# A change to a kernel

A Trainium2 kernel in raw Bass. Each change is traced through the code before it is run; then its result is given, and at the end why.

## The inputs

From the reference program:

~~~python
D_MODEL = 1024
BATCH = 1
SEQ = 512
DEPTH = 1
HEAD_DIM = D_MODEL // 16
RET_HEADS = 8
NSA_HEADS = 8
NSA_KV_GROUPS = 2
HEADS_PER_GROUP = NSA_HEADS // NSA_KV_GROUPS
RET_WIDTH = RET_HEADS * HEAD_DIM
NSA_WIDTH = NSA_HEADS * HEAD_DIM
MIX_WIDTH = RET_WIDTH + NSA_WIDTH
KV_WIDTH = NSA_KV_GROUPS * HEAD_DIM
RET_CHUNK = 128
RET_ROPE_BASE = 10000.0
NSA_ROPE_BASE = 500000.0
ROPE_DIM = HEAD_DIM // 4
CMP_BLOCK = 32
CMP_STRIDE = 16
CMP_HIDDEN = 256
SLC_BLOCK = 64
SLC_TOPK = 16
WINDOW = 512
NSA_QBLK = 64
NEG = -1e30
BIG = 1e9
EPS = 1e-6
SPLITS = (RET_WIDTH, RET_WIDTH, RET_WIDTH, RET_WIDTH, NSA_WIDTH, 6 * KV_WIDTH, 3 * NSA_HEADS, NSA_WIDTH)
PROJ_WIDTH = sum(SPLITS)
MLA_HEADS = 8
QK_NOPE = 64
QK_ROPE = 32
QK_HEAD = QK_NOPE + QK_ROPE
V_HEAD = 64
Q_LORA = 256
KV_LORA = 128
ROPE_THETA = 10000.0
Q_BLOCK = 128
RWKV_HEADS = 8
RWKV_HEAD = 64
RWKV_DIM = RWKV_HEADS * RWKV_HEAD
DECAY_LORA = 64
AAA_LORA = 64
GATE_LORA = 128
GN_EPS = 64e-5
PEER_HEADS = 8
TOPK = 16
def setup_inputs(seed=0):
    out = dict(first_inputs(seed))
    for name, value in second_inputs(seed + 1).items():
        if name != "x":
            out[name + "_2"] = value
    return out
def setup_inputs(seed=0):
    import zlib
    import numpy as np
    out = dict(_drawn_inputs(seed))
    spreads = {}
    factors = {'g_post': 3.475,
     'cmp_pe_k': 8.0,
     'cmp_w1_k': 3.345,
     'cmp_w2_k': 3.394,
     'cmp_pe_v': 8.0,
     'norm_mix_2': 5.172,
     'q_a_norm_2': 64.0,
     'w_uq_2': 19.383,
     'kv_a_norm_2': 64.0,
     'q_norm_2': 64.0,
     'k_norm_2': 64.0,
     'w_decay_up_2': 64.0,
     'w_aaa_up_2': 3.54,
     'aaa_base_2': 5.076,
     'k_k_2': 64.0,
     'k_a_2': 7.406,
     'r_k_2': 4.053,
     'ln_x_w_2': 64.0,
     'ln_x_b_2': 200.0,
     'norm_ffn_2': 37.6,
     'w_ukv_2': 4.844,
     'w_o_mla_2': 4.837,
     'decay_base_2': 8.0,
     'w_query_2': 8.0,
     'sub_keys1_2': 8.0,
     'sub_keys2_2': 8.0,
     'expert_down_2': 8.0,
     'expert_up_2': 8.0}
    for name, (base, spread) in spreads.items():
        noise = np.random.default_rng([zlib.crc32(name.encode()), seed]).standard_normal(out[name].shape)
        drawn = base * np.exp(spread * noise) if base else spread * noise
        out[name] = __import__('jax').numpy.asarray(drawn.astype(out[name].dtype))
    for name, factor in factors.items():
        out[name] = (out[name] * factor).astype(out[name].dtype)
    return out
~~~

## The kernel

This version passes the check below. Parts that the changes do not touch are left out, as marked.

~~~python
from contextlib import ExitStack
import numpy as np
import concourse.bass as bass
from concourse import mybir
F32 = mybir.dt.float32
F32R = mybir.dt.float32r
BF16 = mybir.dt.bfloat16
I32 = mybir.dt.int32
U32 = mybir.dt.uint32
ALU = mybir.AluOpType
ACT = mybir.ActivationFunctionType
AXX = mybir.AxisListType.X
ADD, SUB, MUL, MAX, MIN, EQ, POW = (ALU.add, ALU.subtract, ALU.mult, ALU.max, ALU.min, ALU.is_equal, ALU.pow)
P = 128
NT = 4
D = 1024
NJ = 8
H = 8
PW1 = 3864
PW2 = 4256
RW = 1792
NE = 16384
NU = NE // 512
NE_ = 16
# ... lines 25 to 59 left out
    def lev(l):
        b = 1 << (l - 1)
        t, s = i[:, None], i[None, :]
        return ((t // (2 * b) == s // (2 * b)) & (t // b % 2 == 1) & (s // b % 2 == 0)).astype(f)
# ... lines 64 to 66 left out
    c2 = np.ascontiguousarray(np.concatenate([e[k].astype(f) for k in C2], axis=1), f)
    return cst, c1, c2
CST = {"ident": 128, "caus": 128, "iota": 128, "bd": 128, "inv": 56, "nhalf": 32}
C1 = {"dec": 1024, "zeta": 8, "xi": 8, "cd": 512, "cneg": 128, "cmul": 128, "hsel": 4}
C2 = {"tri": 128, "mm": 256, "m1": 128, "mt": 768, "sel": 2}
class Queue:
    def __init__(self, sem):
        self.sem, self.n, self.items, self.seen = sem, 0, [], {}
    @property
    def t(self):
        return (self.sem, self.n)
    def wait(self, *toks):
        for sem, n in toks:
            if self.seen.get(id(sem), 0) < n:
                self.seen[id(sem)] = n
                self.items.append(lambda e, sem=sem, n=n: e.wait_ge(sem, n))
    def do(self, fn, *toks, inc=True):
        self.wait(*toks)
        if inc:
            self.n += 1
            self.items.append(lambda e: fn(e).then_inc(self.sem, 1))
        else:
            self.items.append(fn)
        return (self.sem, self.n)
    def dma(self, line, out, in_, *toks, **kw):
        self.wait(*toks)
        line[1] += 16
        self.items.append(lambda e: e.dma_start(out, in_, **kw).then_inc(line[0], 16))
        return (line[0], line[1])
    def emit(self, e):
        for f in self.items:
            f(e)
class Ring:
    def __init__(self, n):
        self.free, self.i = [[] for _ in range(n)], 0
    def take(self):
        k = self.i % len(self.free)
        self.i += 1
        toks, self.free[k] = self.free[k], None
        assert toks is not None, "buffer taken before it was given back"
        return k, toks
    def give(self, k, *toks):
        self.free[k] = list(toks)
class Space:
    def __init__(self, ap, base, size):
        self.ap, self.at, self.end = ap, base, base + size
    def get(self, *shape):
        n = int(np.prod(shape))
        assert self.at + n <= self.end, (self.at, n, self.end)
        v = self.ap[:, self.at:self.at + n]
        self.at += n
        if len(shape) == 1:
            return v
        names = "abcd"[:len(shape)]
        return v.rearrange(f"p ({' '.join(names)}) -> p {' '.join(names)}",
                           **{names[k]: shape[k] for k in range(len(shape))})
    def fork(self, n):
        assert self.at + n <= self.end
        s = Space(self.ap, self.at, n)
        self.at += n
        return s
    def rest(self):
        return Space(self.ap, self.at, self.end - self.at)
def bx(ap, axis, shape):
    return ap.unsqueeze(axis).to_broadcast(list(shape))
def build(nc, A, out, tap=None, stop=None):
    ctx = ExitStack()
    with ctx:
        def sem(name):
            return ctx.enter_context(nc.semaphore(name))
        def line(name):
            return [sem(name), 0]
        PE, V, S, G, SP = [Queue(sem(n)) for n in ("pe", "dve", "act", "pool", "sp")]
        QS = (PE, V, S, G)
        alln = 53208
        NCST = sum(CST.values())
        nlow = 19816
        nph = alln - nlow
# ... lines 145 to 148 left out
        with nc.sbuf_tensor("low", [P, nlow], F32) as low, nc.sbuf_tensor("high", [P, nph], F32) as high:
            pass
        rpiece = {a: ctx.enter_context(nc.sbuf_tensor(f"r{a}", [P, b - a], F32R)) for a, b in zip(cuts, cuts[1:])}
        def rview(at, *shape):
            return Space(rpiece[at][:, :], 0, int(np.prod(shape))).get(*shape)
        root = Space(low[:, :], 0, nlow)
        cst = root.get(NCST)
        C = {}
# ... lines 157 to 164 left out
        hT = root.get(NJ, 512)
# ... lines 166 to 169 left out
        trig = root.get(9, 2, 32)
        NW = 3
# ... lines 172 to 177 left out
        hTl = rview(hT_at, NJ, 512)
        wlo = [rview(wslot_at + 4096 * i, 4096) for i in range(NW)]
        hTh = rview(hi_at, NJ, 512)
        whi = [rview(hi_at + 4096 * (i + 1), 4096) for i in range(2)]
        banks = [ctx.enter_context(nc.psum_tensor(f"ps{i}", [P, 512], F32)) for i in range(8)]
        ps, po = Ring(6), Ring(2)
        class Bank:
            def __init__(self, ring=ps):
                self.ring = ring
                self.k, self.w = ring.take()
                self.ap = banks[self.k + (0 if ring is ps else 6)][:, :]
            def v(self, n, m, parts=P):
                return self.ap[0:parts, 0:n * m].rearrange("p (a b) -> p a b", a=n)
            def give(self, *toks):
                self.ring.give(self.k, *toks)
        lines = iter([line(f"d{i}") for i in range(40)])
        ldone = []
        def load(out_, in_, *toks, q=SP, ln=None):
            return q.dma(ln or next(lines), out_, in_, *toks)
        def wload(*pairs):
            k, w = wring.take()
            for view, src in pairs:
                t = SP.dma(wline[k], view(wslot[k]), src, *w)
            return k, t
        def wblock(src, n):
            k, t = wload((lambda s: s[:, 0:NJ * n].rearrange("p (j n) -> p j n", j=NJ),
                          src.rearrange("(j p) n -> p j n", p=P)))
            return k, t, wslot[k][:, 0:NJ * n].rearrange("p (j n) -> p j n", j=NJ)
        def dbg(name, ap, *toks):
            if tap is not None:
                dst = tap(name, ap)
                t = load(dst, ap, *toks, ln=line("t_" + name))
                ldone.append(t)
                for q in QS:
                    q.wait(t)
        def barrier():
            toks = [q.t for q in QS]
            for q in QS:
                q.wait(*[t for t in toks if t[0] is not q.sem])
                q.wait(q.t)
            return toks
        def pow_nhalf(ap, n, *toks):
            return G.do(lambda e: e.tensor_tensor(ap, ap, nhalf[:, 0:n], POW), *toks)
        def tt(q, out_, a, b, op, *toks):
            return q.do(lambda e: e.tensor_tensor(out_, a, b, op), *toks)
        def ts(q, out_, a, s1, s2, op0, op1, *toks):
            if op1 is None:
                return q.do(lambda e: e.tensor_scalar(out_, a, s1, None, op0), *toks)
            return q.do(lambda e: e.tensor_scalar(out_, a, s1, s2, op0, op1), *toks)
        def stt(out_, a, s, b, op0, op1, *toks):
            return V.do(lambda e: e.scalar_tensor_tensor(out=out_, in0=a, scalar=s, in1=b, op0=op0, op1=op1), *toks)
        def red(out_, a, op, *toks, negate=None):
            return V.do(lambda e: e.tensor_reduce(out_, a, AXX, op, negate=negate), *toks)
        def act(out_, a, f, *toks, **kw):
            return S.do(lambda e: e.activation(out_, a, f, **kw), *toks)
        def cp(q, out_, a, *toks):
            if q is S:
                return act(out_, a, ACT.Copy, *toks)
            return q.do(lambda e: e.tensor_copy(out_, a), *toks)
        def mm(out_, l, r, start, stop, *toks, inc=False):
            return PE.do(lambda e: e.matmul(out_, l, r, start=start, stop=stop), *toks, inc=inc)
        def tr(out_, in_, *toks, inc=False):
            n = in_.shape[0]
            return PE.do(lambda e: e.transpose(out_, in_, ident[0:n, 0:n]), *toks, inc=inc)
# ... lines 242 to 301 left out
        side = []
        side_every = [1, 0]
        def fill():
            side_every[1] += 1
            if side and side_every[1] % side_every[0] == 0:
                side.pop(0)()
        def drain_side():
            while side:
                side.pop(0)()
        accr = Ring(2)
        def mod_pieces(src, which, cc, half, accs, finish):
            st_ = {}
            def sums(js):
# ... lines 315 to 329 left out
            def close():
                ka, _ = st_["a"]
                b = Bank()
                PE.wait(st_["t"], *b.w)
                finish(b, accs[ka])
                accr.give(ka, PE.t)
            return [lambda: sums((0, 1, 2, 3)), lambda: sums((4, 5, 6, 7)), close]
        def mod_cols(src, which, base, cc, half, accs):
            def finish(b, acc):
                for n in range(4):
                    mm(b.ap[:, n:n + 1], acc[:, n * P:(n + 1) * P], nhalf[:, 0:1], True, True, inc=(n == 3))
                ts(V, colm[:, base + 4 * half:base + 4 * half + 4], b.ap[:, 0:4], -2.0, None, MUL, None, PE.t)
                b.give(V.t)
            return mod_pieces(src, which, cc, half, accs, finish)
        def mod_row(src, which, dst, cc, half, accs, mulrow=None):
            def finish(b, acc):
                mm(b.ap, ones, acc, True, True, t_ones, inc=True)
                d_ = dst[:, half * 512:half * 512 + 512]
                tt(V, d_, b.ap, d_, ADD, PE.t, t_rows)
                b.give(V.t)
                if mulrow is not None:
                    tt(V, d_, d_, mulrow[:, half * 512:half * 512 + 512], MUL, V.t)
            return mod_pieces(src, which, cc, half, accs, finish)
        def finish_cols(base, bcol, bat, gp):
            sh, sc = colm[:, base:base + 8], colm[:, base + 8:base + 16]
            tt(V, sh, sh, bcol[:, bat:bat + 8], ADD, V.t, t_cols)
            tt(V, sc, sc, bcol[:, bat + 8:bat + 16], ADD, V.t)
            return stt(sc, sc, 1.0, gp, ADD, MUL, V.t)
        def normalised(xt, ready, spare, after=()):
# ... lines 359 to 372 left out
        def make_hT(xt, ready, base, tcol, spare, after=(), xd=None):
# ... lines 374 to 400 left out
        bt = barrier()
# ... lines 402 to 420 left out
        KT = ph.get(2, 2, 512)
# ... lines 422 to 430 left out
        def proj(w, n, t_, b, c0=0):
            for j in range(NJ):
                mm(b.ap[:, 0:n], hT[:, j, t_ * P:(t_ + 1) * P], w[:, j, c0:c0 + n], j == 0, j == NJ - 1,
                   inc=(j == NJ - 1))
            return PE.t
        tring = Ring(3)
        def turn(src_tok, src, dst_of, evac, *w):
            b = Bank()
            PE.wait(src_tok, *b.w)
            for p in range(4):
                tr(b.ap[:, p * P:(p + 1) * P], src[:, p * P:(p + 1) * P], inc=(p == 3))
            cp(evac, dst_of, b.v(4, P), PE.t, *w)
            b.give(evac.t)
            return PE.t, evac.t
# ... lines 445 to 475 left out
        rring = Ring(2)
        def after_proj_rot(which):
            k, t, w = wblock(A["w_in"][:, which * 512:which * 512 + 512], 512)
            PE.wait(t, *hready, t_cst)
# ... lines 480 to 510 left out
        for t_ in range(NT):
# ... lines 512 to 517 left out
        def silu2(w, off, tk_list):
            for t_ in range(NT):
                b = Bank()
                PE.wait(*b.w)
                tk = proj(w, 512, t_, b)
                k2, w2 = tring.take()
                act(tmp[:, k2, :], b.ap, ACT.Tanh, tk, *w2, scale=0.5)
                r = stt(mix[:, t_, off:off + 512], tmp[:, k2, :], 1.0, b.ap, ADD, MUL, S.t)
                b.give(r)
                tring.give(k2, r)
                tk_list.append(r)
            return tk
# ... lines 530 to 535 left out
        R = ph.get(4, P)
# ... lines 537 to 540 left out
        h3 = lambda ap: ap.rearrange("p (h d) -> p h d", h=H)
# ... lines 542 to 615 left out
        for t_ in range(NT):
# ... lines 617 to 634 left out
        kb, tb, wb = wblock(A["w_in"][:, 3072:3352], 280)
# ... lines 636 to 639 left out
        for t_ in range(NT):
# ... lines 641 to 691 left out
        bt = barrier()
# ... lines 693 to 701 left out
        ht = a1.get(256)
        ring3 = [(a1.get(512), a1.get(512)) for _ in range(3)]
# ... lines 704 to 716 left out
        for x, nm in enumerate(("cmp_w1_k", "cmp_w1_v")):
# ... lines 718 to 763 left out
        class Attention:
            def __init__(self, bufs):
                self.bufs, self.pr, self.tr_, self.a, self.b, self.i = bufs, Ring(3), Ring(3), [], [], 0
            def feed(self, t_, q, k, v, out_, sum_, nmx, scale=1.0, ready=(), done=None):
                n = (t_ + 1) * P
                b = Bank()
                PE.wait(*b.w, *ready)
                mm(b.ap[:, 0:n], q, k, True, False)
                mm(b.ap[:, t_ * P:n], identb, cmaskb, False, True, inc=True)
                kx, wx = self.pr.take()
                Pb = self.bufs[kx][0]
                red(nmx, b.ap[:, 0:n], MAX, PE.t, negate=True)
                if scale != 1.0:
                    ts(V, nmx, nmx, scale, None, MUL, None, V.t)
                act(Pb[:, 0:n], b.ap[:, 0:n], ACT.Exp, V.t, *wx, bias=nmx, scale=scale, accum_out=sum_)
                b.give(S.t)
                self.a.append((t_, kx, S.t, v, out_, done))
                self.step(2, 1)
            def step(self, na, nb):
                fill()
                if len(self.a) > na:
                    self.turn()
                if len(self.b) > nb:
                    self.product()
            def flush(self):
                while self.a or self.b:
                    self.step(0, 1 if self.a else 0)
# ... lines 791 to 804 left out
            def product(self):
                t_, ky, tc, v, out_, done = self.b.pop(0)
                PE.wait(tc)
                for kb in range(t_ + 1):
                    mm(out_, self.bufs[ky][1][:, kb * P:(kb + 1) * P], v(kb), kb == 0, kb == t_, inc=(kb == t_))
                self.tr_.give(ky, PE.t)
                if done:
                    done()
# ... lines 813 to 821 left out
        for which, base in ((0, 16), (1, 24), (3, 32), (4, 40)):
            for half in range(2):
                side += mod_cols(A["w_ada_2"], which, base, 1, half, accs)
        for which, dst in ((2, gt1_2), (5, gt2_2)):
# ... lines 826 to 829 left out
        side_every[0] = 1
        pipe = Attention(ring3)
# ... lines 832 to 836 left out
        def compressed(t_, stage):
# ... lines 838 to 876 left out
            if stage == 3:
                ob = Bank()
                PE.wait(cst_["t"], t_vc, *ob.w)
                for g in range(2):
                    mm(ob.ap[:, g * 256:g * 256 + 256], pt8[:, g], vcbd[:, g].rearrange("p a d -> p (a d)"), True,
                       True, inc=(g == 1))
                attd[t_] = tt(V, h3(att[:, t_, :]), ob.v(H, 64), bx(sv[:, 8:16], 2, (P, H, 64)), MUL, cst_["g"], PE.t)
                ob.give(V.t)
        def weigh(t_, kind, ob):
            kS, sv = cst_[t_]
            o_ = 16 + 24 * kind
# ... lines 888 to 902 left out
        for t_ in range(NT):
            sl = slice(t_ * P, (t_ + 1) * P)
            n = (t_ + 1) * P
            for kind in range(2):
                ob = Bank(po)
                PE.wait(*ob.w)
                o_ = 16 + 24 * kind
                sv = cst_[t_][1]
# ... lines 911 to 927 left out
        def transpose_into_hT(src, n, toks):
            for j in range(n):
                b = Bank()
                PE.wait(*b.w, *toks)
                for t_ in range(NT):
                    tr(b.ap[:, t_ * P:(t_ + 1) * P], src[:, t_, j * P:(j + 1) * P], inc=(t_ == NT - 1))
                q = V if j % 2 else S
                cp(q, hT[:, j, :], b.ap, PE.t, t_h1)
                b.give(q.t)
            return (S.t, V.t)
# ... lines 938 to 942 left out
        for t_ in range(NT):
# ... lines 944 to 957 left out
        for t_ in range(NT):
# ... lines 959 to 961 left out
        hready = make_hT(xt, (t_x1,), 16, t_col2, (mix, sm[:, 0, :]), (V.t, t_h2))
        dbg("h2T", hT, *hready)
        bt = barrier()
        for q in QS:
            q.wait(t_xsp)
        if stop in ("b1", "ret"):
            return finish(nc, ctx, (PE, V, S, G, SP), ldone)
        ph = whole.rest()
        omla = ph.get(NT, 512)
        m2 = ph.rest()
        nrm = m2.get(2, 96)
        qan = m2.get(4)
        ln3 = next(lines)
        load(nrm[:, 0, :], A["q_norm_2"].partition_broadcast(P), *bt, t_xsp, q=G, ln=ln3)
        load(nrm[:, 1, :], A["k_norm_2"].partition_broadcast(P), q=G, ln=ln3)
        load(qan[:, 0:2], A["q_a_norm_2"], q=G, ln=ln3)
        t_nrm = load(qan[:, 2:3], A["kv_a_norm_2"], q=G, ln=ln3)
        mqT = m2.get(H, 512)
        mkT = m2.get(H, 512)
        mv = m2.get(NT, 512)
        lat = m2.get(NT, 416)
        lT = m2.get(3, 512)
        qk = m2.get(2, 2, H, 96)
        sq = m2.get(2, H, 96)
        mst = m2.get(NT, 64)
        ring3 = [(m2.get(512), m2.get(512)) for _ in range(3)]
        tmp = m2.get(3, 512)
        pst = m2.get(2, 512)
        tring = Ring(3)
        psr = Ring(2)
        k, t, w = wblock(A["w_in_2"][:, 0:416], 416)
        PE.wait(t, *hready)
        for t_ in range(NT):
            b = Bank()
            PE.wait(*b.w)
# ... lines 997 to 1000 left out
        psd = A["ps"]
        zrow = m2.get(RW // 16)
        G.do(lambda e: e.memset(zrow, 0.0))
        ln4 = [next(lines) for _ in range(3)]
        t_ps = [(x[0], 0) for x in ln4]
        t_ps[2] = load(psd[0:1, :].rearrange("a (p n) -> (a p) n", p=16), zrow[0:16, :], G.t, q=S, ln=ln4[2])
        pw = [None]
        side_every[0] = 1
        for blk, (c0, n) in enumerate(((416, 512), (928, 512), (1440, 512), (1952, 256))):
            def job(t_, c0=c0, n=n):
# ... lines 1011 to 1027 left out
        for t_ in range(NT):
# ... lines 1029 to 1039 left out
        for t_ in range(NT):
# ... lines 1041 to 1044 left out
        for _ in range(4):
            fill()
        for t_ in range(NT):
# ... lines 1048 to 1065 left out
        t_mq = []
        for t_ in range(NT):
# ... lines 1068 to 1104 left out
            cp(G, k_[:, :, 64:96], bx(lat[:, t_, 384:416], 1, (P, H, 32)), t_kr)
            r = rope_part(q_[:, :, 64:96], H, 16, trig[:, 5 + t_, 0, 0:16], trig[:, 5 + t_, 1, 0:16], tq)
            if t_ == 0:
                fill()
                fill()
            fill()
            for which, src, dst in ((0, q_, mqT), (1, k_, mkT)):
                for n in range(2):
                    b = Bank()
                    PE.wait(*b.w, r, tk_)
                    for hh in range(4):
                        tr(b.ap[0:96, hh * P:(hh + 1) * P], src[:, 4 * n + hh, :], inc=(hh == 3))
                    cp(S, dst[0:96, 4 * n:4 * n + 4, sl], b.v(4, P, 96), PE.t)
                    b.give(S.t)
            qkr.give(kx, PE.t)
            t_mq.append((S.t, V.t))
        wring.give(k, PE.t)
        drain_side()
        SC = float(np.float32(96 ** -0.5))
        pipe = Attention(ring3)
        def normalise(t_, ob):
            V.do(lambda e: e.reciprocal(mst[:, t_, 48:56], mst[:, t_, 32:40]), S.t)
            tt(V, h3(omla[:, t_, :]), ob.v(H, 64), bx(mst[:, t_, 48:56], 2, (P, H, 64)), MUL, V.t, PE.t)
            ob.give(V.t)
        for t_ in range(NT):
            sl = slice(t_ * P, (t_ + 1) * P)
            ob = Bank(po)
            PE.wait(*ob.w)
            for h in range(H):
                pipe.feed(t_, mqT[0:96, h, sl], mkT[0:96, h, 0:(t_ + 1) * P],
                          lambda kb, h=h: mv[:, kb, h * 64:h * 64 + 64], ob.ap[:, h * 64:h * 64 + 64],
                          mst[:, t_, 32 + h:33 + h], mst[:, t_, 40 + h:41 + h], SC, t_mq[t_],
                          (lambda t_=t_, ob=ob: normalise(t_, ob)) if h == 7 else None)
        pipe.flush()
        dbg("omla", omla, V.t)
        bt = barrier()
        if stop == "mla":
            return finish(nc, ctx, (PE, V, S, G, SP), ldone)
        r2 = Space(high[:, :], NT * 512, nph - NT * 512)
        K2 = {}
        c2 = r2.get(sum(C2.values()))
        o = 0
        for kx, n in C2.items():
            K2[kx] = c2[:, o:o + n]
            o += n
        rows = r2.get(RW + 7 * 512)
        ln5 = next(lines)
        load(c2, A["c2"], *bt, *t_ps, q=G, ln=ln5)
        o = 0
        RWS = []
        for nm, n in (("mu_shift_2", RW), ("decay_base_2", 512), ("aaa_base_2", 512), ("k_k_2", 512), ("k_a_2", 512),
                      ("r_k_2", 512), ("ln_x_w_2", 512), ("ln_x_b_2", 512)):
            t_row = load(rows[:, o:o + n], A[nm].partition_broadcast(P), q=G, ln=ln5)
            RWS.append(rows[:, o:o + n])
            o += n
        mu, dbase, abase, kkw, kaw, rkw, lnw, lnb = RWS
        pp = r2.get(RW)
        prs = [r2.get(RW) for _ in range(2)]
        loT = r2.get(2, P)
        L, a_, kh, e1, e2, e3, bt_, y_ = [r2.get(512) for _ in range(8)]
        gs = [r2.get(512) for _ in range(2)]
        kks = [r2.get(512) for _ in range(2)]
        X1 = r2.get(4, 2, P)
        BK = r2.get(4, 2, P)
        MM = r2.get(2, 4, 4, P)
        Xb = [r2.get(4, P) for _ in range(2)]
        XTb = [r2.get(4, P) for _ in range(2)]
        T1b = [r2.get(4, P) for _ in range(2)]
        AMb = [r2.get(4, P) for _ in range(2)]
        T_ = [r2.get(4, P) for _ in range(3)]
        PCm = r2.get(2, 4, P)
        pcc = r2.get(4, 2)
        rst = r2.get(64)
        k, t_up = wload((lambda s: s[0:64, 0:512], A["w_decay_up_2"]), (lambda s: s[64:128, 0:512], A["w_aaa_up_2"]),
                        (lambda s: s[:, 512:1024], A["w_gate_up_2"]))
        kup = k
        wup = wslot[k]
        ln6 = next(lines)
        v4 = lambda ap: ap.rearrange("p (a b) -> p a b", a=4)
        G.do(lambda e: e.memset(T_[0], 0.0))
        t_T = G.t
        cur = 0
        oro = A["orw"]
        lnm = [line(f"m{i}") for i in range(2)]
        prep = {}
        def mix_pieces(t_):
            pr, g_, kk = prs[t_ % 2], gs[t_ % 2], kks[t_ % 2]
            rs = rst[:, 32 * (t_ % 2):32 * (t_ % 2) + 8]
            s = prep[t_] = {}
            r_, k_, v_ = pr[:, 0:512], pr[:, 512:1024], pr[:, 1024:1536]
            wd, gd = pr[:, 1536:1600], pr[:, 1664:1792]
            def loads():
                bt = [q.t for q in QS]
                load(pp, psd[1 + t_ * P:1 + (t_ + 1) * P, :], *bt, *t_ps, ln=lnm[t_ % 2])
                s["in"] = load(pr, psd[t_ * P:(t_ + 1) * P, :], ln=lnm[t_ % 2])
            def shift1():
                s["x"] = tt(V, pr, pr, pp, SUB, s["in"])
            def shift2():
                s["x"] = tt(V, pr, pr, mu, MUL, s["x"], t_row)
            def shift3():
                tt(V, pr, pr, pp, ADD, s["x"])
                s["p"] = V.t
            def low():
                act(wd, wd, ACT.Tanh, s["p"])
                act(gd, gd, ACT.Tanh, scale=0.5)
                ts(V, gd, gd, 0.5, 0.5, MUL, ADD, S.t)
                s["low"] = V.t
            def turned():
                b = Bank()
                PE.wait(*b.w, s["low"])
                for j in range(2):
                    tr(b.ap[:, j * P:(j + 1) * P], pr[:, 1536 + j * P:1536 + (j + 1) * P], inc=(j == 1))
                cp(V, loT, b.v(2, P), PE.t)
                b.give(V.t)
                s["loT"] = V.t
            def up():
                b0, b1, b2 = Bank(), Bank(), Bank()
                PE.wait(*b0.w, *b1.w, *b2.w, s["loT"], t_up)
                mm(b0.ap, loT[0:64, 0], wup[0:64, 0:512], True, True, inc=True)
                mm(b1.ap, loT[64:128, 0], wup[64:128, 0:512], True, True, inc=True)
                mm(b2.ap, loT[:, 1], wup[:, 512:1024], True, True, inc=True)
                if t_ == NT - 1:
                    wring.give(kup, PE.t)
                tt(V, L, b0.ap, dbase, ADD, PE.t, t_row)
                b0.give(V.t)
                tt(V, a_, b1.ap, abase, ADD)
                b1.give(V.t)
                cp(S, g_, b2.ap, PE.t)
                b2.give(S.t)
                act(L, L, ACT.Tanh, V.t, scale=0.5)
                act(a_, a_, ACT.Tanh, scale=0.5)
                s["L"] = S.t
            def key():
                ts(V, L, L, -0.5 * EM05, -0.5 * EM05, MUL, ADD, s["L"])
                s["L"] = V.t
                ts(V, a_, a_, 0.5, 0.5, MUL, ADD)
                tt(V, kk, k_, kkw, MUL, t_row, s["p"])
                tt(G, e3, kk, kk, MUL, V.t)
                red(rs, h3(e3), ADD, G.t)
                ts(V, rs, rs, 1e-24, None, MAX, None, V.t)
                pow_nhalf(rs, 8, V.t)
                tt(V, h3(kk), h3(kk), bx(rs, 2, (P, H, 64)), MUL, G.t)
                s["kk"] = V.t
            return [loads, shift1, shift2, shift3, low, turned, up, key]
        def tail_pieces(t_):
            rs = rst[:, 32 * (t_ % 2):32 * (t_ % 2) + 32]
            v_, g_ = prs[t_ % 2][:, 1024:1536], gs[t_ % 2]
            def mean():
                red(rs[:, 16:24], h3(y_), ADD, V.t)
                ts(V, rs[:, 16:24], rs[:, 16:24], -1.0 / 64, None, MUL, None, V.t)
                tt(V, h3(y_), h3(y_), bx(rs[:, 16:24], 2, (P, H, 64)), ADD, V.t)
                tt(G, e3, y_, y_, MUL, V.t)
                tt(G, h3(v_), h3(v_), bx(rs[:, 8:16], 2, (P, H, 64)), MUL)
            def var():
                red(rs[:, 24:32], h3(e3), ADD, G.t)
                ts(V, rs[:, 24:32], rs[:, 24:32], 1.0 / 64, 64e-5, MUL, ADD, V.t)
                pow_nhalf(rs[:, 24:32], 8, V.t)
                tt(V, h3(y_), h3(y_), bx(rs[:, 24:32], 2, (P, H, 64)), MUL, G.t)
                tt(V, y_, y_, lnw, MUL, V.t)
            def end():
                tt(V, y_, y_, lnb, ADD, V.t)
                tt(V, y_, y_, v_, ADD, V.t)
                tt(V, y_, y_, g_, MUL, V.t)
                if tap is not None:
                    dbg(f"y{t_}", y_, V.t)
                t_y[0] = load(oro[t_ * P:(t_ + 1) * P, :], y_, V.t, ln=ln6)
            return [mean, var, end]
        t_y = [(ln6[0], 0)]
        for piece in mix_pieces(0):
            piece()
        for t_ in range(NT):
            s_ = prep[t_]
            pr, g_, kk = prs[t_ % 2], gs[t_ % 2], kks[t_ % 2]
            r_, k_, v_ = pr[:, 0:512], pr[:, 512:1024], pr[:, 1024:1536]
            sb8 = rst[:, 32 * (t_ % 2) + 8:32 * (t_ % 2) + 16]
            t_p = s_["p"]
            barrier()
            bc = Bank()
            PE.wait(*bc.w, s_["L"])
# ... lines 1284 to 1289 left out
            t_pc = PE.t
            mean, var, end = tail_pieces(t_ - 1) if t_ else [lambda: None] * 3
            loads, sh1, sh2, sh3, low, turned, up, key = mix_pieces(t_ + 1) if t_ + 1 < NT else [lambda: None] * 8
            work = iter([(mean,), (var,), (end, loads), (), (sh1,), (sh2,), (sh3,), (low,), (turned, up), (key,)])
            def between():
                for piece in next(work):
                    piece()
# ... lines 1297 to 1348 left out
            def masked(l, e):
                return tt(G, AMb[e], MM[:, e, :, 0, :], bx(K2["mt"][:, l * P:(l + 1) * P], 1, (P, 4, P)), MUL,
                          *am_w[e])
# ... lines 1352 to 1382 left out
            BV, U, WT, SA = T1b[0].rearrange("p a b -> p (a b)"), T1b[1].rearrange("p a b -> p (a b)"), \
# ... lines 1384 to 1413 left out
            for c in range(2):
                rw = slice(64 * c, 64 * c + 64)
                Tc, Tn = T_[cur], T_[(cur + 1) % 3]
                b = Bank()
                PE.wait(*b.w, t_WT, t_T)
                for p in range(4):
                    mm(b.ap[rw, p * P:(p + 1) * P], WT[:, p, rw], Tc[:, p], True, True, inc=(p == 3))
# ... lines 1421 to 1428 left out
                for p in range(4):
                    cs = slice(p * P, (p + 1) * P)
                    mm(b.ap[:, cs], kh[rw, cs], v_[rw, cs], True, False)
                    mm(b.ap[:, cs], bt_[rw, cs], SA[rw, cs], False, True, inc=(p == 3))
                tt(V, Tn, Tc, b.v(4, P), ADD, PE.t)
                b.give(V.t)
                tt(V, Tn, Tn, PCm[:, c], MUL, V.t, t_PC)
                t_T = V.t
                cur = (cur + 1) % 3
                between()
            b = Bank()
            PE.wait(*b.w, t_sa)
            for h in range(H):
                mm(b.ap[:, hs(h)], MM[:, h % 2, h // 2, 1, :], SA[:, hs(h)], True, False)
                mm(b.ap[:, hs(h)], MM[:, h % 2, h // 2, 3, :], v_[:, hs(h)], False, True, inc=(h == 7))
            cp(S, y_, by.ap, t_by, t_y[0])
            by.give(S.t)
            tt(V, y_, y_, b.ap, ADD, PE.t, S.t)
            b.give(V.t)
        for piece in tail_pieces(NT - 1):
            piece()
        bt = [*barrier(), t_y[0]]
        if stop == "rwkv":
            return finish(nc, ctx, (PE, V, S, G, SP), ldone)
        def split_ops(raw, hi, lo, toks, hi_toks, q):
            a = act(hi, raw, ACT.Copy, *toks, *hi_toks)
            return tt(q, lo, raw, hi.bitcast(F32), SUB, a)
        hring = Ring(2)
        loq = [V]
        class Stream:
            def __init__(self, srcs):
                self.srcs, self.loaded, self.split, self.at = srcs, [], [], 0
            def load_to(self, n):
                while len(self.loaded) < min(n, len(self.srcs)):
                    src = self.srcs[len(self.loaded)]
                    if len(src.shape) == 3:
                        self.loaded.append(wload((lambda s: s.rearrange("p (j n) -> p j n", j=src.shape[1]), src)))
                    else:
                        self.loaded.append(wload((lambda s: s, src)))
            def split_to(self, n):
                while len(self.split) < min(n, len(self.srcs)):
                    k, t = self.loaded[len(self.split)]
                    kh, wh = hring.take()
                    r = []
                    for o in range(0, 4096, 1024):
                        c = slice(o, o + 1024)
                        r.append(split_ops(wslot[k][:, c], whi[kh][:, c], wlo[k][:, c], [t], wh, loq[0]))
                    self.split.append((k, kh, r))
            def enter(self):
                self.load_to(self.at + 2)
                self.split_to(self.at + 1)
                self.load_to(self.at + 3)
                self.split_to(self.at + 2)
                k, kh, r = self.split[self.at]
                self.at += 1
                self.cur = (k, kh)
                return whi[kh], wlo[k], r
            def leave(self, *cur):
                k, kh = cur
                wring.give(k, PE.t)
                hring.give(kh, PE.t)
        def mm3(out_, lh, ll, rh, rl, start, stop, inc=False):
            mm(out_, lh, rh, start, False)
            mm(out_, lh, rl, False, False)
            mm(out_, ll, rh, False, stop, inc=inc)
        srcs = [A[n].rearrange("(j p) n -> p j n", p=P) for n in ("w_o_mla_2", "w_o_rwkv_2")]
        srcs += [A["w_in_2"][:, 2208 + n * 512:2720 + n * 512].rearrange("(j p) n -> p j n", p=P) for n in range(4)]
        srcs += [A["w_out_2"][:, n * 512:n * 512 + 512].rearrange("(j p) n -> p j n", p=P) for n in range(2)]
        srcs += [A["w_query_2"][:, n * 512:n * 512 + 512].rearrange("(j p) n -> p j n", p=P) for n in range(4)]
        srcs += [A["down"][u] for u in range(NE_)]
        for i in range(NU - NE_):
            srcs += [A["down"][NE_ + i]]
            srcs += [A["up"][i]]
            srcs += [A["up"][NE_ + i]]
        ws_ = Stream(srcs)
        def jn(ap):
            return ap.rearrange("p (j n) -> p j n", j=NJ)
        def up_chunk(wh, wl, m, ht=()):
            b = Bank()
            PE.wait(*b.w)
            for j in range(NJ):
                if ht:
                    PE.wait(ht[j])
                c = slice(m * P, (m + 1) * P)
                mm3(b.ap, wh[:, j, c], wl[:, j, c], hTh[:, j, :], hTl[:, j, :], j == 0, j == NJ - 1,
                    inc=(j == NJ - 1))
            return b
        def jn(ap):
            return ap.rearrange("p (j n) -> p j n", j=NJ)
        def jproj(wh, wl, t_, lh, ll, n, ht=()):
            b = Bank()
            PE.wait(*b.w)
            c = slice(t_ * P, (t_ + 1) * P)
            for j in range(n):
                if ht:
                    PE.wait(ht[j])
                mm3(b.ap, lh[:, j, c], ll[:, j, c], wh[:, j, :], wl[:, j, :], j == 0, j == n - 1, inc=(j == n - 1))
            return b
        ph = Space(high[:, :], NT * 512, hi_at - nlow - NT * 512)
        xt = ph.get(NT, D)
        mix = ph.get(NT, D)
        orr = ph.get(NT, 512)
        assert ph.at == a_at - nlow + 4096
        oT = [ph.get(4, 512) for _ in range(2)]
        oTl = [rview(a_at + 4096 + 2048 * i, 4, 512) for i in range(2)]
        oTh = [rview(nlow, 4, 512), rview(a_at + 2048, 4, 512)]
        tg = ph.get(2, 512)
        ss3 = ph.get(16)
        t_or = load(orr, oro.rearrange("(t p) d -> p t d", p=P), *bt, q=G, ln=next(lines))
        ws_.load_to(3)
        ot = [[], []]
        for which, src, w_ in ((0, omla, ()), (1, orr, (t_or,))):
            tk = []
            for j in range(4):
                b = Bank()
                PE.wait(*b.w, *w_)
                for t_ in range(NT):
                    tr(b.ap[:, t_ * P:(t_ + 1) * P], src[:, t_, j * P:(j + 1) * P], inc=(t_ == NT - 1))
                q = V if j % 2 else S
                tk.append(cp(q, oT[which][:, j, :], b.ap, PE.t))
                b.give(q.t)
            for j in range(4):
                ot[which].append(split_ops(oT[which][:, j, :], oTh[which][:, j, :], oTl[which][:, j, :],
                                           [tk[j], PE.t], (), V))
            if which == 0:
                ws_.split_to(1)
        ht = [split_ops(hT[:, j, :], hTh[:, j, :], hTl[:, j, :], (), (), V) for j in range(NJ)]
        for which in range(2):
            wh, wl, r = ws_.enter()
            cur = ws_.cur
            PE.wait(*r, *ot[which])
            wh, wl = [x.rearrange("p (j n) -> p j n", j=4) for x in (wh, wl)]
            for n in range(2):
                nc_ = slice(n * 512, n * 512 + 512)
                for t_ in range(NT):
                    b = jproj(wh[:, :, nc_], wl[:, :, nc_], t_, oTh[which], oTl[which], 4)
                    q = S if t_ % 2 else V
                    cp(q, (mix, xt)[which][:, t_, nc_], b.ap, PE.t)
                    b.give(q.t)
            ws_.leave(*cur)
        t_z = (S.t, V.t)
        gring = Ring(2)
        for which in range(2):
            for n in range(2):
                wh, wl, r = ws_.enter()
                cur = ws_.cur
                PE.wait(*r, *ht)
                nc_ = slice(n * 512, n * 512 + 512)
                for t_ in range(NT):
                    b = jproj(jn(wh), jn(wl), t_, hTh, hTl, NJ)
                    kx, wx = gring.take()
                    act(tg[:, kx, :], b.ap, ACT.Tanh, PE.t, *wx, scale=0.5)
                    b.give(S.t)
                    dst = mix[:, t_, nc_]
                    if which == 0:
                        stt(dst, tg[:, kx, :], 1.0, dst, ADD, MUL, S.t, *t_z)
                        gring.give(kx, V.t)
                    else:
                        stt(tg[:, kx, :], tg[:, kx, :], 1.0, xt[:, t_, nc_], ADD, MUL, S.t)
                        tt(G, dst, dst, tg[:, kx, :], ADD, V.t)
                        gring.give(kx, G.t)
                ws_.leave(*cur)
        t_x2 = load(xt, A["xs"].rearrange("(t p) d -> p t d", p=P), V.t, G.t, q=G, ln=next(lines))
        t_h1 = PE.t
        mtok = transpose_into_hT(mix, NJ, (G.t, V.t))
        ht = [split_ops(hT[:, j, :], hTh[:, j, :], hTl[:, j, :], mtok, (t_h1,), V) for j in range(NJ)]
# ... lines 1595 to 1610 left out
        bt = barrier()
# ... lines 1612 to 1620 left out
        ht = [split_ops(hT[:, j, :], hTh[:, j, :], hTl[:, j, :], hready, (), V) for j in range(NJ)]
# ... lines 1622 to 1656 left out
        side_every[0] = 1
# ... lines 1658 to 1667 left out
        e3 = early.get(3, P)
        NEGF = -3.0e38
        s_free = []
        def top16(n, src, vals, idx):
            def mx(m, o):
                s_, v_ = src(m), vals(m)[:, o:o + 8]
                return V.do(lambda e: e.max(v_, s_), tk[m])
            def ix(m, o):
                s_, v_, i_ = src(m), vals(m)[:, o:o + 8], idx(m)[:, o:o + 8]
                return V.do(lambda e: e.max_index(i_, v_, s_), tk[m])
            def rp(m, o):
                s_, v_ = src(m), vals(m)[:, 0:8]
                return V.do(lambda e: e.match_replace(s_, v_, s_, NEGF), tk[m])
# ... lines 1681 to 1684 left out
        def scores(t_):
            kx, wx = sbr.take()
            sc = sb_[:, kx]
            for n in range(4):
                b = Bank()
                PE.wait(*b.w, t_qT, t_sk)
                for m in range(4):
                    mm(b.ap[:, m * P:(m + 1) * P], qT[:, 4 * n + m, t_ * P:(t_ + 1) * P], sk[:, m % 2, :], True, True,
                       inc=(m == 3))
                cp(S, sc[:, 4 * n:4 * n + 4, :], b.v(4, P), PE.t, *wx)
                b.give(S.t)
            return kx, S.t
        nxt_sc = scores(0)
        for t_ in range(NT):
# ... lines 1699 to 1742 left out
        bt = barrier()
        TB, NTB = 32, 16
# ... lines 1745 to 1754 left out
        def onehots(tok):
            kx, wx = ohr.take()
            a = tt(V, oh[kx], bx(bx(iota, 1, (P, 4, P)), 1, (P, 2, 4, P)),
                   bx(hkT[:, 0:2, tok:tok + 4], 3, (P, 2, 4, P)), EQ, *wx)
            o1 = oh[kx][:, 0]
            return kx, tt(G, o1, o1, bx(hkT[:, 2, tok:tok + 4], 2, (P, 4, P)), MUL, a)
# ... lines 1761 to 1786 left out
        bt = [q.t for q in QS]
        SP.wait(*bt)
        V.wait(*bt)
        G.wait(*bt)
        S.wait(*bt)
        ls = Space(high[:, :], 0, hi_at - nlow)
        Y = ls.get(NT, D)
        Gb = [ls.get(NTB, 4, TB) for _ in range(2)]
        NA = 4
# ... lines 1796 to 1800 left out
        Aring, mring, gring = Ring(NA), Ring(2), Ring(2)
# ... lines 1802 to 1804 left out
        def fetch(u):
            kg, wg = gring.take()
            gload[u] = (kg, G.dma(gline[kg], Gb[kg].rearrange("p b a t -> p b (a t)"),
                                  gd_[:, :, 4 * u:4 * u + 4, :].rearrange("b p a t -> p b (a t)"), *wg))
            if u < NE_:
                ka_, wa = Aring.take()
                where[u] = (ka_, [G.dma(aline[ka_], Ab[ka_].rearrange("p m t -> p (m t)"), A["au"][u], *wa)] * 4)
# ... lines 1812 to 1824 left out
        def gates(u):
            kg, t = gload[u]
            ka_, toks = where[u]
            km, wm = mring.take()
            r = []
            for m in range(4):
                a = Ab[ka_][:, m, :].rearrange("p (b t) -> p b t", b=NTB)
                x = tt(V, a, a, Gb[kg][:, :, m, :], MUL, t, toks[m])
                r.append(split_ops(Ab[ka_][:, m, :], Ah[km][:, m, :], Al[ka_][:, m, :], [x], wm, V))
            gring.give(kg, V.t)
            mtok_[u] = (ka_, km, r)
# ... lines 1836 to 1870 left out
        for t_ in range(NT):
# ... lines 1872 to 1876 left out
def finish(nc, ctx, queues, ldone):
    PE, V, S, G, SP = queues
    SP.wait(*ldone)
    block = ctx.enter_context(nc.Block())
    @block.sync
    def _(e):
        SP.emit(e)
    @block.gpsimd
    def _(e):
        G.emit(e)
    @block.scalar
    def _(e):
        S.emit(e)
    @block.vector
    def _(e):
        V.emit(e)
    @block.tensor
    def _(e):
        PE.emit(e)
# ... lines 1896 to 1929 left out
def program(nc, shapes, tap=None, stop=None):
    A = {}
    for name, (shape, dt) in shapes.items():
        A[name] = nc.dram_tensor("in_" + name, shape, dt, kind="ExternalInput").ap()
    for name, shape in (("xs", (512, D)), ("ps", (513, RW)), ("orw", (512, 512)), ("gd", (16, P, P, 32)), ("au", (NE_, P, 2048))):
        A[name] = nc.dram_tensor("scratch_" + name, shape, F32, kind="Internal").ap()
    out = nc.dram_tensor("out_0", (512, D), F32, kind="ExternalOutput").ap()
    build(nc, A, out, tap, stop)
def kernel(**inputs):
    import concourse.bacc as bacc
    from concourse.bass_utils import run_bass_kernel_spmd
    arrays = layout(inputs)
    nc = bacc.Bacc("TRN2", target_bir_lowering=False, num_devices=1)
    program(nc, {k: (v.shape, mybir.dt.from_np(v.dtype)) for k, v in arrays.items()})
    r = run_bass_kernel_spmd(nc, [{"in_" + k: v for k, v in arrays.items()}], core_ids=[0])
    return r.results[0]["out_0"].reshape(1, 512, 1024)
~~~

## The check

Each version is built for the chip and then run in the instruction-level simulator with its race detector on. The run must end, and the outputs must be finite and agree with the reference within bounds. A version can fail by a data race, a semaphore race, a deadlock, NaN or inf, wrong values, a read of memory that it has not written, or a refusal by the build. The simulator fills memory that was never written with NaN and refuses most reads of bytes that still belong to an earlier tile.

## Change 1, to the kernel above

~~~diff
--- before.py
+++ after.py
@@ -979,12 +979,13 @@
         mqT = m2.get(H, 512)
         mkT = m2.get(H, 512)
         mv = m2.get(NT, 512)
+        mst = m2.get(NT, 64)
+        ring3 = [(m2.get(512), m2.get(512)) for _ in range(3)]
+        mla_end = m2.at
         lat = m2.get(NT, 416)
         lT = m2.get(3, 512)
         qk = m2.get(2, 2, H, 96)
         sq = m2.get(2, H, 96)
-        mst = m2.get(NT, 64)
-        ring3 = [(m2.get(512), m2.get(512)) for _ in range(3)]
         tmp = m2.get(3, 512)
         pst = m2.get(2, 512)
         tring = Ring(3)
@@ -1120,50 +1121,35 @@
             t_mq.append((S.t, V.t))
         wring.give(k, PE.t)
         drain_side()
-        SC = float(np.float32(96 ** -0.5))
-        pipe = Attention(ring3)
-        def normalise(t_, ob):
-            V.do(lambda e: e.reciprocal(mst[:, t_, 48:56], mst[:, t_, 32:40]), S.t)
-            tt(V, h3(omla[:, t_, :]), ob.v(H, 64), bx(mst[:, t_, 48:56], 2, (P, H, 64)), MUL, V.t, PE.t)
-            ob.give(V.t)
-        for t_ in range(NT):
-            sl = slice(t_ * P, (t_ + 1) * P)
-            ob = Bank(po)
-            PE.wait(*ob.w)
-            for h in range(H):
-                pipe.feed(t_, mqT[0:96, h, sl], mkT[0:96, h, 0:(t_ + 1) * P],
-                          lambda kb, h=h: mv[:, kb, h * 64:h * 64 + 64], ob.ap[:, h * 64:h * 64 + 64],
-                          mst[:, t_, 32 + h:33 + h], mst[:, t_, 40 + h:41 + h], SC, t_mq[t_],
-                          (lambda t_=t_, ob=ob: normalise(t_, ob)) if h == 7 else None)
-        pipe.flush()
-        dbg("omla", omla, V.t)
-        bt = barrier()
-        if stop == "mla":
-            return finish(nc, ctx, (PE, V, S, G, SP), ldone)
-        r2 = Space(high[:, :], NT * 512, nph - NT * 512)
+        top = Space(high[:, :], mla_end, nph - mla_end)
+        r2 = Space(high[:, :], NT * 512, mla_end - NT * 512)
+        bt = [q.t for q in QS]
         K2 = {}
-        c2 = r2.get(sum(C2.values()))
+        c2 = top.get(sum(C2.values()))
         o = 0
         for kx, n in C2.items():
             K2[kx] = c2[:, o:o + n]
             o += n
-        rows = r2.get(RW + 7 * 512)
+        rows = top.get(RW + 7 * 512)
         ln5 = next(lines)
-        load(c2, A["c2"], *bt, *t_ps, q=G, ln=ln5)
+        load(c2, A["c2"], *bt, ln=ln5)
         o = 0
         RWS = []
         for nm, n in (("mu_shift_2", RW), ("decay_base_2", 512), ("aaa_base_2", 512), ("k_k_2", 512), ("k_a_2", 512),
                       ("r_k_2", 512), ("ln_x_w_2", 512), ("ln_x_b_2", 512)):
-            t_row = load(rows[:, o:o + n], A[nm].partition_broadcast(P), q=G, ln=ln5)
+            t_row = load(rows[:, o:o + n], A[nm].partition_broadcast(P), ln=ln5)
             RWS.append(rows[:, o:o + n])
             o += n
         mu, dbase, abase, kkw, kaw, rkw, lnw, lnb = RWS
-        pp = r2.get(RW)
-        prs = [r2.get(RW) for _ in range(2)]
-        loT = r2.get(2, P)
-        L, a_, kh, e1, e2, e3, bt_, y_ = [r2.get(512) for _ in range(8)]
-        gs = [r2.get(512) for _ in range(2)]
-        kks = [r2.get(512) for _ in range(2)]
+        pp = top.get(RW)
+        prs = [top.get(RW) for _ in range(2)]
+        loT = top.get(2, P)
+        rst = top.get(64)
+        L, a_, e1, e2, bt_, y_ = [top.get(512) for _ in range(6)]
+        e3 = trig.rearrange("p a b c -> p (a b c)")[:, 0:512]
+        gs = [top.get(512) for _ in range(2)]
+        kks = [top.get(512) for _ in range(2)]
+        kh = r2.get(512)
         X1 = r2.get(4, 2, P)
         BK = r2.get(4, 2, P)
         MM = r2.get(2, 4, 4, P)
@@ -1174,16 +1160,12 @@
         T_ = [r2.get(4, P) for _ in range(3)]
         PCm = r2.get(2, 4, P)
         pcc = r2.get(4, 2)
-        rst = r2.get(64)
         k, t_up = wload((lambda s: s[0:64, 0:512], A["w_decay_up_2"]), (lambda s: s[64:128, 0:512], A["w_aaa_up_2"]),
                         (lambda s: s[:, 512:1024], A["w_gate_up_2"]))
         kup = k
         wup = wslot[k]
         ln6 = next(lines)
         v4 = lambda ap: ap.rearrange("p (a b) -> p a b", a=4)
-        G.do(lambda e: e.memset(T_[0], 0.0))
-        t_T = G.t
-        cur = 0
         oro = A["orw"]
         lnm = [line(f"m{i}") for i in range(2)]
         prep = {}
@@ -1271,7 +1253,30 @@
             return [mean, var, end]
         t_y = [(ln6[0], 0)]
         for piece in mix_pieces(0):
-            piece()
+            side.append(piece)
+        side_every[0] = 2
+        SC = float(np.float32(96 ** -0.5))
+        pipe = Attention(ring3)
+        def normalise(t_, ob):
+            V.do(lambda e: e.reciprocal(mst[:, t_, 48:56], mst[:, t_, 32:40]), S.t)
+            tt(V, h3(omla[:, t_, :]), ob.v(H, 64), bx(mst[:, t_, 48:56], 2, (P, H, 64)), MUL, V.t, PE.t)
+            ob.give(V.t)
+        for t_ in range(NT):
+            sl = slice(t_ * P, (t_ + 1) * P)
+            ob = Bank(po)
+            PE.wait(*ob.w)
+            for h in range(H):
+                pipe.feed(t_, mqT[0:96, h, sl], mkT[0:96, h, 0:(t_ + 1) * P],
+                          lambda kb, h=h: mv[:, kb, h * 64:h * 64 + 64], ob.ap[:, h * 64:h * 64 + 64],
+                          mst[:, t_, 32 + h:33 + h], mst[:, t_, 40 + h:41 + h], SC, t_mq[t_],
+                          (lambda t_=t_, ob=ob: normalise(t_, ob)) if h == 7 else None)
+        pipe.flush()
+        dbg("omla", omla, V.t)
+        drain_side()
+        bt = barrier()
+        G.do(lambda e: e.memset(T_[0], 0.0))
+        t_T = G.t
+        cur = 0
         for t_ in range(NT):
             s_ = prep[t_]
             pr, g_, kk = prs[t_ % 2], gs[t_ % 2], kks[t_ % 2]
@@ -1445,11 +1450,6 @@
             by.give(S.t)
             tt(V, y_, y_, b.ap, ADD, PE.t, S.t)
             b.give(V.t)
-        for piece in tail_pieces(NT - 1):
-            piece()
-        bt = [*barrier(), t_y[0]]
-        if stop == "rwkv":
-            return finish(nc, ctx, (PE, V, S, G, SP), ldone)
         def split_ops(raw, hi, lo, toks, hi_toks, q):
             a = act(hi, raw, ACT.Copy, *toks, *hi_toks)
             return tt(q, lo, raw, hi.bitcast(F32), SUB, a)
@@ -1491,8 +1491,11 @@
             mm(out_, lh, rh, start, False)
             mm(out_, lh, rl, False, False)
             mm(out_, ll, rh, False, stop, inc=inc)
-        srcs = [A[n].rearrange("(j p) n -> p j n", p=P) for n in ("w_o_mla_2", "w_o_rwkv_2")]
-        srcs += [A["w_in_2"][:, 2208 + n * 512:2720 + n * 512].rearrange("(j p) n -> p j n", p=P) for n in range(4)]
+        srcs = []
+        for which, nm in ((0, "w_o_mla_2"), (1, "w_o_rwkv_2")):
+            srcs += [A[nm].rearrange("(j p) n -> p j n", p=P)]
+            srcs += [A["w_in_2"][:, 2208 + n * 512:2720 + n * 512].rearrange("(j p) n -> p j n", p=P)
+                     for n in (2 * which, 2 * which + 1)]
         srcs += [A["w_out_2"][:, n * 512:n * 512 + 512].rearrange("(j p) n -> p j n", p=P) for n in range(2)]
         srcs += [A["w_query_2"][:, n * 512:n * 512 + 512].rearrange("(j p) n -> p j n", p=P) for n in range(4)]
         srcs += [A["down"][u] for u in range(NE_)]
@@ -1524,6 +1527,14 @@
                     PE.wait(ht[j])
                 mm3(b.ap, lh[:, j, c], ll[:, j, c], wh[:, j, :], wl[:, j, :], j == 0, j == n - 1, inc=(j == n - 1))
             return b
+        ws_.load_to(3)
+        for piece in tail_pieces(NT - 1):
+            piece()
+        bt = [*barrier(), t_y[0]]
+        for q in QS:
+            q.wait(t_y[0])
+        if stop == "rwkv":
+            return finish(nc, ctx, (PE, V, S, G, SP), ldone)
         ph = Space(high[:, :], NT * 512, hi_at - nlow - NT * 512)
         xt = ph.get(NT, D)
         mix = ph.get(NT, D)
@@ -1535,8 +1546,8 @@
         tg = ph.get(2, 512)
         ss3 = ph.get(16)
         t_or = load(orr, oro.rearrange("(t p) d -> p t d", p=P), *bt, q=G, ln=next(lines))
-        ws_.load_to(3)
         ot = [[], []]
+        gring = Ring(2)
         for which, src, w_ in ((0, omla, ()), (1, orr, (t_or,))):
             tk = []
             for j in range(4):
@@ -1550,12 +1561,10 @@
             for j in range(4):
                 ot[which].append(split_ops(oT[which][:, j, :], oTh[which][:, j, :], oTl[which][:, j, :],
                                            [tk[j], PE.t], (), V))
-            if which == 0:
-                ws_.split_to(1)
-        ht = [split_ops(hT[:, j, :], hTh[:, j, :], hTl[:, j, :], (), (), V) for j in range(NJ)]
-        for which in range(2):
             wh, wl, r = ws_.enter()
             cur = ws_.cur
+            if which == 0:
+                ht = [split_ops(hT[:, j, :], hTh[:, j, :], hTl[:, j, :], (), (), V) for j in range(NJ)]
             PE.wait(*r, *ot[which])
             wh, wl = [x.rearrange("p (j n) -> p j n", j=4) for x in (wh, wl)]
             for n in range(2):
@@ -1566,9 +1575,7 @@
                     cp(q, (mix, xt)[which][:, t_, nc_], b.ap, PE.t)
                     b.give(q.t)
             ws_.leave(*cur)
-        t_z = (S.t, V.t)
-        gring = Ring(2)
-        for which in range(2):
+            t_z = (S.t, V.t)
             for n in range(2):
                 wh, wl, r = ws_.enter()
                 cur = ws_.cur
~~~

### Trace

1. The hunks, in diff order.
- Hunk 1: `mst` and `ring3` move ahead of `lat`, and `mla_end = m2.at` is new.
- Hunk 2: the MLA attention and its barrier leave this place. `top` and `r2` split the high space, `e3` becomes a view of `trig`, and the c2 and row loads go to SP without `*t_ps`.
- Hunk 3: `rst` moves to `top`, and the memset of `T_[0]` moves away.
- Hunk 4: `mix_pieces(0)` becomes side work (period 2) inside the attention, followed by `drain_side()`, `barrier()` and the memset.
- Hunk 5: the last tail pieces, barrier and stop test leave.
- Hunk 6: `srcs` is reordered.
- Hunk 7: `ws_.load_to(3)`, then the tail and the barrier return, with new waits for `t_y[0]`.
- Hunks 8 to 10: the transpose loop, the projection loop and the gate loop become one loop over `which`; `t_z` and `gring` move.

2. Space in `high`, in floats. The old `r2` starts at NT*512 = 2048, directly after `omla`, so `high` offsets count from 0. `nrm` and `qan` end at 2244, `mqT` 6340, `mkT` 10436, `mv` 12484, `mst` 12740, `ring3` 15812 = `mla_end`. `nph` is 53208 - 19816 = 33392, so `top` holds 17580 floats.
`top` needs 1282 + 5376 + 1792 + 3584 + 256 + 64 + 3072 + 1024 + 1024 = 17474, or 69896 bytes of 70320. It fits.
`r2` holds 13764. It needs 512 + 1024 + 1024 + 4096 + 4*1024 + 1536 + 1024 + 8 = 13320, or 53280 bytes of 55056. It fits.

3. Do the c2 and row loads overwrite bytes still in use? Relative to `mla_end`, the old tenants are `lat` 0..1664, `lT` ..3200, `qk` ..6272, `sq` ..7808, `tmp` ..9344, `pst` ..10368, `zrow` ..10480. `c2` and `rows` end at 6658, inside `sq`. Those bytes have engine users, and SP waits on `bt = [q.t for q in QS]`, taken after `drain_side()`. The `pst` and `zrow` stores tracked by `t_ps` lie above 9344, so dropping `*t_ps` exposes nothing here.

4. Do the first loads of `pp` and `prs[0]` hit `pst`? `pp` is 6658..8450 and `prs[0]` 8450..10242, so `prs[0]` does overlap `pst`. `load(pp, psd[...], *bt, *t_ps, ...)` comes first on SP, and the `pr` load follows the same waits. This covers both the reuse of `pst` and the DRAM read of `psd`. `job` is left out, but `t_ps` is the token list that the earlier version also used. `prs[1]` (10242..12034) is loaded later, with the wait already made. `loT`, `rst`, `L` and the rest lie above 12034, free of MLA tenants.

5. `e3` on `trig`: `trig` is 9*2*32 = 576 floats, and the rearranged view takes 512. Could `tt(G, e3, kk, kk, MUL, V.t)` overwrite a table that rope still reads? `rope_part` is left out, but every MLA rope was queued before the first side piece. SP's load waits for all four engines' counters, V waits for `s["in"]`, and G waits for V. So every earlier reader has finished, whichever engine it used. The last printed reader of `trig` is the MLA loop, and all operands start at partition 0.

6. Side pieces in the attention: `fill()` runs at the head of each `step`. `feed` captures `S.t` in its tuple before `step`, its `V.t` is taken directly after `red` or `ts`, and no fill comes between `product()` and `normalise`. With period 2, eight pieces need about sixteen of 32 feeds, and `drain_side()` takes any remainder.
Banks: `turned` takes one and `up` takes three from a ring of six. The printed feed holds none, since it gives its bank before `step`. `turn` is left out; `po` is separate. Every token waited for belongs to an earlier queued instruction, so no printed wait forms a cycle.

7. Inside the pieces: `shift2` waits for `s["x"]` and `t_row`. `t_row` is 9*16 = 144 on `ln5`, the full count of all nine DMAs. The Trainium skill's page "DMA: Bandwidth & Descriptors" says that only a full count shows all data landed; intermediate counts are never waited on. Who orders `c2` for G and PE? V waited for 144, then `barrier()` makes G, S and PE wait for V.
`up` reads `wup` after `t_up`, and `L` is written in `top`, away from the attention's buffers.

8. `r2` overlays `mqT`, `mkT`, `mv`, `mst` and `ring3`. The eight side pieces name neither `kh` nor any other `r2` buffer. `memset(T_[0])` comes after `pipe.flush()` and `barrier()`. The memset's reader waits for `t_T`, so this reuse closes.

9. The early `ws_.load_to(3)`: three slots must be given back. `wring.give(kup, PE.t)` is queued when `up` runs for t_ = 3, during trip 2, after the three matmuls that read `wup`. SP waits for that token. The load views use source shapes 4 by 1024 and 8 by 512, both 4096. The last tail's first `red` still gets the `V.t` of the final `y_` add, since `load_to` adds only SP work.

10. Phase end: is `y_` in `top` overwritten while its store reads it? `bt` includes `t_y[0]`, and the new loop makes all four engines wait for it. G's load of `orr` waits for `*bt`, which also orders the DRAM read.

11. Source order: `srcs` is now mla, gate 0, gate 1, rwkv, gate 2, gate 3. The merged loop enters one `w_o` and then two gates per `which`, which matches. Ring trips: enter 0 loads three and splits two. After `leave`, enter 1 loads number 3 into the returned slot and splits number 2. Each enter has one leave, so neither ring is over-taken.

12. Layout of the merged loop: `xt` 2048..6144, `mix` ..10240, `orr` ..12288, `oT` 12288..16384, `tg` next. `oTh[0]` covers `omla` and `oTh[1]` covers `orr`; each split waits for `PE.t` after its transposes. Gate work for which = 0 touches `mix` and `tg` only, so it cannot damage `orr` or `xt`.

13. The moved `t_z` needs care. For which = 1, `stt(tg, ..., xt[:, t_, nc_], ADD, MUL, S.t)` has no `*t_z`. Formerly the which = 0 gates waited for a `t_z` taken after both projections, covering V's own copies into `xt`. "VectorE: DVE Perf Modes" in the Trainium skill says that a same-engine read after write is not made safe by DRAIN. Does anything now order V's copy before V's read?
Number the eight projection banks 0..7. V copies at 0, 2, 4, 6. Gate banks are 8..15, and with six banks, bank use 8 waits for the give of 2, use 10 for 4, use 12 for 6. Gate n=0, t_=0 (use 8) reads the copy of 0: V's token of 2 covers it. Use 10 reads 2, covered too. Use 12 reads 4, covered by 10, and use 14 reads 6, covered by 12. PE's matmul then precedes S's act, and V's `stt` waits for `S.t`. The chain V, PE, S, V exists for every tile. S-written tiles are covered by the later `S.t`. The question closes on `b.give(q.t)` and `PE.wait(*b.w)`.

14. Other loop hazards: for which = 0, `*t_z` holds both counters after the copies. For which = 1, G reads `mix` after `V.t`, newer than the first gate's writes. `gring` is shared: slots return with `V.t`, then `G.t`, and act takes those tokens. `ht` is formed at which = 0 before its first use, and PE waits for it. The final `xt` reload waits for `V.t` and `G.t`.

15. Weighing: no printed step leads to a fault. The riskiest new access is V's read of `xt` without `t_z`, closed by the bank gives through PE and S. Second is `e3` over `trig`, closed by SP's wait for all engines. The left-out parts of the RWKV loop and `job` leave some doubt. The forecast is that this version passes.

Verdict before the run: it passes the check (chance of passing: 86 in 100).

### Result

The version passed the check.

## Why change 1 passed

A near version failed with a data race:

~~~text
RaceCondition: Single-core race (core 0)
WRITE(r49112) without proper synchronization with prior op READ(high) that updates d15 to 64, but this WRITE only waited on d15 >= 48. The prior op is SDMA packets on HWDGE queue of SP (qSPDynamicHW) engines 0,1,2,3,4,5,6,7,8,9,10,11,12,13,14,15 (#76 on engine 0).
Prior Instruction I-184 :  SP DMACopy wait:S[dve]>=964 out=[dt.float32@scratch_orw_set+196608:[[512, 128], [1, 512]]] in=[dt.float32@high_set+30726:[[33392, 128], [1, 512]]] queue=qSPDynamicHW mode=Copy oob_is_err=True cce_op=AluOpType.bypass single_packet=False ant_dge_precooked=True  update:S[d15]+=16
[cut]
~~~

From that version to this one:

~~~diff
--- before.py
+++ after.py
@@ -1532,4 +1532,6 @@
             piece()
         bt = [*barrier(), t_y[0]]
+        for q in QS:
+            q.wait(t_y[0])
         if stop == "rwkv":
             return finish(nc, ctx, (PE, V, S, G, SP), ldone)
~~~

The tightest place is the last store from `y_`. Change 1 moves `y_` into `top`: 15812 + 14914 = 30726 in `high`, the offset that the message prints, and `scratch_orw` offset 196608 = 384*512 marks the last tile.

The overwritten piece `r49112` runs to 53208, or 29296..33392 in `high`, and so covers `y_` (30726..31238). It is likely `whi[1]`; the cuts are not printed.

In the near version the first `ws_.enter()` splits two blocks. Its second split likely makes ScalarE write that piece after waiting only for the weight load and engine counters. `barrier()` covers engines, not the DMA still reading `y_`. The `d15 >= 48` is the earlier `t_y[0]` wait in `cp(S, y_, by.ap, t_by, t_y[0])`; the last store raises it to 64.

The added `for q in QS: q.wait(t_y[0])` supplies the wait for 64. The deciding rule comes from the message, and the Trainium skill's page "DMA: Bandwidth & Descriptors" agrees that only the full count shows the DMA is finished.

The kernel before change 1 kept `y_` at 17922..18434, outside that piece. It also ran the `orr` transposes, which wait for `t_or`, before the first `enter()`.

On a chip. No chip run of this version is shown, and a pass in the simulator leaves that open.

The trace in hindsight. The forecast was right. Step 10 decided it: it asks whether `y_` is overwritten during its store and closes on the waits for `t_y[0]`. It names no overwriter, and step 12's layout omits the high split buffers. Step 15 ranks the `xt` read and `e3` as riskiest instead.

Step 11 is false in "enter 0 loads three and splits two": `ws_.load_to(3)` had already loaded all three, so enter 0 loads none and splits two. Enter 1 does load number 3 and split number 2.

Steps 5 and 6 lean on left-out `rope_part` and `turn`; step 4 on `job`. The pass settles those doubts for the simulator only.

To carry over. When a change moves a buffer that a DMA stores from, find which later writers now cover its new address and check that each is ordered after that store, as by a wait for its full count, its own or that of an engine it has waited for, since a barrier over engine counters alone does not include it.
